# A change to a kernel

A Trainium2 kernel in raw Bass for eight cores. Each change is traced through the code before it is run; then its result is given, and at the end why.

## The inputs

From the reference program:

~~~python
D_MODEL = 1024
BATCH = 8
SEQ = 2048
DEPTH = 2
DEC_BATCH = 128
DEC_SEQ = 8
PAST_LEN = 16384
PAGE_SIZE = 128
MIX = D_MODEL
W_A = MIX // 4
W_B = MIX // 4
W_C = MIX // 4
W_D = MIX - W_A - W_B - W_C
K_A = 3
H_B = 4
DV = W_B // H_B
DK = DV // 2
GATE_RANK = 16
GATE_TAU = 16.0
GLA_CHUNK = 16
K_C = 31
H_D = 4
D_CHUNK = 128
D_FF = 4 * D_MODEL
ALPHA = (2 * DEPTH) ** 0.25
BETA = (8 * DEPTH) ** -0.25
LN_EPS = 1e-5
SEG = (3 * W_A, H_B * DK, H_B * DK, W_B, W_B, GATE_RANK, 2 * W_C, 2 * W_D)
IN_COLS = int(sum(SEG))
SPLIT_AT = tuple(int(s) for s in np.cumsum(SEG)[:-1])
kernel_name = 'hymba_style_conv_gla_conformer_gmlp_step'
def setup_inputs(seed: int = 0) -> dict:
    key = jax.random.key(seed)
    ks = jax.random.split(key, 32)
    def nrm(k, shape, s):
        return jax.random.normal(k, shape, jnp.float32) * s
    return {
        'x_prompt': nrm(ks[0], (BATCH, SEQ, D_MODEL), 1.0),
        'x_sample': nrm(ks[1], (DEC_BATCH, DEC_SEQ, D_MODEL), 1.0),
        'state_conv_a': nrm(ks[2], (DEPTH, DEC_BATCH, K_A - 1, W_A), 1.0),
        'state_gla': nrm(ks[3], (DEPTH, DEC_BATCH, H_B, DK, DV), 0.5),
        'state_conv_c': nrm(ks[4], (DEPTH, DEC_BATCH, K_C - 1, W_C), 0.5),
        'w_in': nrm(ks[5], (DEPTH, D_MODEL, IN_COLS), D_MODEL ** -0.5),
        'a_conv_w': nrm(ks[6], (DEPTH, K_A, W_A), K_A ** -0.5),
        'b_gate_w2': nrm(ks[7], (DEPTH, GATE_RANK, H_B * DK), GATE_RANK ** -0.5),
        'b_gate_b': nrm(ks[8], (DEPTH, H_B * DK), 0.01),
        'b_norm_g': 1.0 + nrm(ks[9], (DEPTH, W_B), 0.01),
        'c_conv_w': nrm(ks[10], (DEPTH, K_C, W_C), K_C ** -0.5),
        'c_conv_b': nrm(ks[11], (DEPTH, W_C), 0.01),
        'c_ln_g': 1.0 + nrm(ks[12], (DEPTH, W_C), 0.01),
        'c_ln_b': nrm(ks[13], (DEPTH, W_C), 0.01),
        'd_ln_g': 1.0 + nrm(ks[14], (DEPTH, W_D), 0.01),
        'd_ln_b': nrm(ks[15], (DEPTH, W_D), 0.01),
        'd_ws': nrm(ks[16], (DEPTH, H_D, D_CHUNK, D_CHUNK), D_CHUNK ** -0.5),
        'd_bs': 1.0 + nrm(ks[17], (DEPTH, H_D, D_CHUNK), 0.01),
        'w_out': nrm(ks[18], (DEPTH, MIX, D_MODEL), BETA * MIX ** -0.5),
        'ln1_g': 1.0 + nrm(ks[19], (DEPTH, D_MODEL), 0.01),
        'ln1_b': nrm(ks[20], (DEPTH, D_MODEL), 0.01),
        'w_ff1': nrm(ks[21], (DEPTH, D_MODEL, D_FF), D_MODEL ** -0.5),
        'w_ff2': nrm(ks[22], (DEPTH, D_FF, D_MODEL), BETA * D_FF ** -0.5),
        'ln2_g': 1.0 + nrm(ks[23], (DEPTH, D_MODEL), 0.01),
        'ln2_b': nrm(ks[24], (DEPTH, D_MODEL), 0.01),
    }
~~~

## The kernel

This version passes the check below. Parts that the changes do not touch are left out, as marked.

~~~python
import os
import numpy as np
import ml_dtypes
from contextlib import ExitStack
import concourse.bass as bass
import concourse.mybir as mybir
from concourse.bass_utils import run_bass_kernel_spmd
F32 = mybir.dt.float32
BF16 = mybir.dt.bfloat16
ALU = mybir.AluOpType
AF = mybir.ActivationFunctionType
AX = mybir.AxisListType
DEPTH = 2
ALPHA = float((2 * DEPTH) ** 0.25)
EPS = 1e-5
NCV = 77
GR = 64
ENGS = ("pe", "act", "dve", "pool", "sp")
NSB = 4
WCOLS = 4224
TABLES = {AF.Exp: {6}, AF.Ln: {6}, AF.Silu: {18}, AF.Tanh: {11, 18}, AF.Gelu_apprx_tanh: {11}}
def I(name, *a, **k):
    return lambda e: getattr(e, name)(*a, **k)
class Op:
    __slots__ = ("eng", "fns", "reads", "writes", "deps", "signal", "cnt", "dkey", "didx", "cost",
                 "lat", "nbytes", "key", "tab", "seq", "left", "succ", "ready", "order", "edges")
    def __init__(self, eng, fns, reads, writes, dkey, cost, lat, nbytes, tab):
        self.eng = eng
        self.fns = fns
        self.reads = reads
        self.writes = writes
        self.deps = []
        self.edges = []
        self.signal = False
        self.cnt = 0
        self.dkey = dkey
        self.didx = 0
        self.cost = cost
        self.lat = lat
        self.nbytes = nbytes
        self.tab = tab
        self.key = 0.0
        self.seq = 0
        self.left = 0
        self.succ = []
        self.ready = 0.0
        self.order = 0
class Prog:
    def __init__(self, nc):
        self.nc = nc
        self.all = []
        self.lw = {}
        self.rd = {}
        self.span = []
        self.cur = None
    def phase(self, start, length=1.0):
        self.cur = (start, length, [])
        self.span.append(self.cur)
    def add(self, eng, fns, reads=(), writes=(), dkey=None, cost=100.0, lat=60.0, nbytes=0, tab=None):
        ps_r = [r for r in reads if r[0] == "ps"]
        if ps_r:
            reads = [r for r in reads if r[0] != "ps"]
            writes = list(writes) + [r for r in ps_r if r not in writes]
        if not isinstance(fns, list):
            fns = [fns]
        op = Op(eng, fns, tuple(reads), tuple(writes), dkey, cost, lat, nbytes, tab)
        deps = []
        for r in op.reads:
            w = self.lw.get(r)
            if w is not None:
                deps.append(w)
        for w in op.writes:
            p = self.lw.get(w)
            if p is not None:
                deps.append(p)
            q = self.rd.get(w)
            if q:
                deps.extend(q)
        for r in op.reads:
            self.rd.setdefault(r, []).append(op)
        for w in op.writes:
            self.lw[w] = op
            self.rd[w] = []
        seen = set()
        for d in deps:
            if id(d) in seen or d is op:
                continue
            seen.add(id(d))
            op.deps.append(d)
        op.seq = len(self.all)
        self.all.append(op)
        self.cur[2].append(op)
        return op
    def pe(self, mms, reads=(), writes=()):
        cost = sum(c for _, c in mms)
        return self.add("pe", [f for f, _ in mms], reads, writes, cost=cost, lat=200.0)
    def act(self, fn, reads=(), writes=(), n=512, tab=None):
        return self.add("act", fn, reads, writes, cost=190.0 + 0.833 * n, lat=60.0, tab=TABLES.get(tab))
    def dve(self, fn, reads=(), writes=(), n=512, rate=1.04):
        return self.add("dve", fn, reads, writes, cost=130.0 + rate * n, lat=60.0)
    def pool(self, fn, reads=(), writes=(), n=64):
        return self.add("pool", fn, reads, writes, cost=800.0 + 2.3 * n, lat=60.0)
    def dma(self, q, out, in_, reads=(), writes=(), dkey=None, nbytes=65536, **kw):
        cost = 1300.0 if q == "pool" else 70.0
        return self.add(q, I("dma_start", out=out, in_=in_, **kw), reads, writes, dkey=(q, dkey), cost=cost,
                        lat=2000.0, nbytes=nbytes)
    def set_keys(self):
        for start, length, ops in self.span:
            tot = sum(o.cost for o in ops if o.eng == "pe") or 1.0
            cum = 0.0
            for o in ops:
                o.key = start + length * cum / tot
                if o.eng == "pe":
                    cum += o.cost
    def schedule(self):
        self.set_keys()
        for o in self.all:
            o.left = len(o.deps)
            o.succ = []
            o.ready = 0.0
        for o in self.all:
            for d in o.deps:
                d.succ.append(o)
        ready = {e: [] for e in ENGS}
        for o in self.all:
            if o.left == 0:
                ready[o.eng].append(o)
        free = {e: 0.0 for e in ENGS}
        out = {e: [] for e in ENGS}
        dma_free = 0.0
        table = None
        n = len(self.all)
        done = 0
        while done < n:
            be, bt = None, 1e18
            for e in ENGS:
                if ready[e]:
                    t = max(free[e], min(o.ready for o in ready[e]))
                    if t < bt:
                        be, bt = e, t
            best, bk = None, None
            for o in ready[be]:
                if o.ready <= bt:
                    k = o.key
                    if be == "act" and o.tab and table is not None and not (o.tab & table):
                        k += 0.08
                    if bk is None or (k, o.seq) < bk:
                        best, bk = o, (k, o.seq)
            o = best
            ready[be].remove(o)
            cost = o.cost
            if be == "act" and o.tab:
                if table is not None and (o.tab & table):
                    table = o.tab & table
                else:
                    cost += 1300.0
                    table = set(o.tab)
            end = bt + cost
            free[be] = end
            fin = end + o.lat
            if o.dkey is not None:
                s = max(end, dma_free)
                dma_free = s + o.nbytes / 220.0
                fin = dma_free + o.lat
            o.order = done
            done += 1
            out[be].append(o)
            for s in o.succ:
                s.ready = max(s.ready, fin)
                s.left -= 1
                if s.left == 0:
                    ready[s.eng].append(s)
        self.est = max(free.values())
        return out
    def finalize(self, stack):
        nc = self.nc
        self.ops = self.schedule()
        self.dkeys = {}
        for e in ENGS:
# ... lines 180 to 193 left out
        for e in ENGS:
# ... lines 195 to 199 left out
            self.esem[e] = stack.enter_context(nc.semaphore("sem_" + e))
        self.dsem = {}
        for i, k in enumerate(self.dkeys):
            self.dsem[k] = stack.enter_context(nc.semaphore("dsem%d" % i))
    def emit(self, block):
        emap = {"pe": "tensor", "act": "scalar", "dve": "vector", "pool": "gpsimd", "sp": "sync"}
        prog = self
        def mk(ename):
            def body(eng):
                waited = {}
                for op in prog.ops[ename]:
# ... lines 211 to 222 left out
                    for k, (s, v) in need.items():
                        if waited.get(k, 0) >= v:
                            continue
                        eng.wait_ge(s, v)
                        waited[k] = v
                    for f in op.fns:
# ... lines 229 to 233 left out
                if ename == "sp":
                    for k, lst in prog.dkeys.items():
                        v = 16 * len(lst)
                        if waited.get(("d", k), 0) < v:
                            eng.wait_ge(prog.dsem[k], v)
            return body
        for ename in ENGS:
# ... lines 241 to 243 left out
class Buf:
    def __init__(self, t, pstride, off, n, esz, ns, boff):
        self.t = t
        self.pstride = pstride
        self.off = off
        self.n = n
        self.esz = esz
        self.ns = ns
        self.boff = boff
    def k(self, lo=0, hi=None):
        if hi is None:
            hi = self.n
        b0 = self.boff + lo * self.esz
        b1 = self.boff + hi * self.esz
        return [(self.ns, g) for g in range(b0 // GR, (b1 - 1) // GR + 1)]
    def ap(self, off, dims, parts=128, p0=0):
        return bass.AP(self.t, p0 * self.pstride + self.off + off, [[self.pstride, parts]] + [list(d) for d in dims])
    def c(self, c0, n, parts=128, p0=0):
        return self.ap(c0, [[1, n]], parts, p0)
    def sub(self, lo, n):
        return Buf(self.t, self.pstride, self.off + lo, n, self.esz, self.ns, self.boff + lo * self.esz)
def mm(out, lhsT, rhs, n, start, stop, fp32=False, **kw):
    c = max(n, 56) / 2.4 + 2.5
    return (I("matmul", out, lhsT, rhs, start=start, stop=stop, **kw), c * 4 if fp32 else c)
def tr(out, in_, ident, n, fp32=False):
    c = max(n, 56) / 2.4 + 2.5
    return (I("transpose", out, in_, ident), c * 2 if fp32 else c)
def build_program():
    nc = bass.Bass("TRN2", target_bir_lowering=False)
    def din(name, shape, dt=F32):
        return nc.dram_tensor(name, shape, dt, kind="ExternalInput")
    def dout(name, shape):
        return nc.dram_tensor(name, shape, F32, kind="ExternalOutput")
    def dint(name, shape, dt):
        return nc.dram_tensor(name, shape, dt, kind="Internal")
# ... lines 279 to 311 left out
    xb2_d = dint("xb2", [NSB, 128, 8 * 640], BF16)
    def DAP(t, off, dims):
        return bass.AP(t, off, [list(d) for d in dims])
    st = ExitStack()
    with st:
        P = Prog(nc)
        def mk(name, n, dt):
            t = st.enter_context(nc.sbuf_tensor("s_" + name, [128, n], dt))
            esz = 4 if dt == F32 else 2
            return Buf(t, n, 0, n, esz, name, 0)
        NTX = 640
        xbM = mk("xbM", 8 * NTX, BF16)
        xbF = mk("xbF", 8 * NTX, BF16)
        ymix = mk("ymix", 8 * NTX, BF16)
        hbuf = mk("hbuf", 16 * NTX, BF16)
# ... lines 327 to 355 left out
        SCRB = 41 * 1024
        scr_t = st.enter_context(nc.sbuf_tensor("scr", [128, SCRB // 2], BF16))
        scr_h = {BF16: scr_t, F32: scr_t.bitcast(F32)}
        class Arena:
            def __init__(self, base):
                self.top = base
            def carve(self, n, dt):
                esz = 4 if dt == F32 else 2
                b0 = (self.top + 63) // 64 * 64
                self.top = b0 + n * esz
                assert self.top <= SCRB, ("scratch overflow", self.top)
                return Buf(scr_h[dt], SCRB // esz, b0 // esz, n, esz, "scr", b0)
        pst = st.enter_context(nc.psum_tensor("pst", [128, 4096], F32))
        pst_bf = pst.bitcast(BF16)
        class Bank:
            def __init__(self, i):
                self.f = Buf(pst, 4096, 512 * i, 512, 4, "ps", 2048 * i)
                self.b = Buf(pst_bf, 8192, 1024 * i, 1024, 2, "ps", 2048 * i)
                self.key = [("ps", i)]
            def c(self, c0, n, parts=128, p0=0):
                return self.f.c(c0, n, parts, p0)
            def ap(self, off, dims, parts=128, p0=0):
                return self.f.ap(off, dims, parts, p0)
            def k(self, *a):
                return self.key
        banks = [Bank(i) for i in range(8)]
        ctr = {"M": 0, "F": 0, "ev": 0}
        def mbank():
            ctr["M"] += 1
            return banks[ctr["M"] % 4]
        def fbank():
            ctr["F"] += 1
            return banks[4 + ctr["F"] % 4]
        def evac(out_ap, in_ap, reads, writes, n, eng=None):
            if eng is None:
                ctr["ev"] += 1
                eng = "act" if ctr["ev"] % 2 else "dve"
            if eng == "act":
                P.act(I("activation", out_ap, in_ap, AF.Copy), reads, writes, n)
            else:
                P.dve(I("tensor_copy", out_ap, in_ap), reads, writes, n)
        MT = [(0, 512), (512, 1024), (1024, 1552), (1552, 2064), (2064, 2576)]
        def w_src(l, ti):
            if ti < 5:
                c0, c1 = MT[ti]
                n = c1 - c0
                return DAP(win_d, l * 1024 * 2576 + c0, [[2576, 128], [128 * 2576, 8], [1, n]]), n
            ti -= 5
            if ti < 2:
                return DAP(wout_d, l * 1024 * 1024 + 512 * ti, [[1024, 128], [128 * 1024, 8], [1, 512]]), 512
            ti -= 2
            half, ti = divmod(ti, 8)
            if ti < 4:
                g = half * 4 + ti
                return DAP(wff1_d, l * 1024 * 4096 + 512 * g, [[4096, 128], [128 * 4096, 8], [1, 512]]), 512
            ti -= 4
            ch, part = divmod(ti, 2)
            row = half * 2048 + part * 1024
            return DAP(wff2_d, l * 4096 * 1024 + row * 1024 + ch * 512, [[1024, 128], [128 * 1024, 8], [1, 512]]), 512
        wcnt = {"M": 0, "F": 0}
        def w_load(kind, S, l, ti):
            ring = mring if kind == "M" else fring
            i = wcnt[kind] % len(ring)
            wcnt[kind] += 1
            slot = ring[i]
            src, n = w_src(l, ti)
            gi = l * 23 + ti
            img = DAP(wc_d, gi * 128 * WCOLS, [[WCOLS, 128], [1, 8 * n]])
            nb = 128 * 8 * n * 2
            if S == 0:
                P.dma("pool", slot.ap(0, [[n, 8], [1, n]]), src, [], slot.k(), dkey=(kind, i), nbytes=nb * 1.6)
                P.dma("sp", img, slot.c(0, 8 * n), slot.k(), [("wc", gi)], dkey=("st" + kind, i), nbytes=nb)
            else:
                P.dma("sp", slot.c(0, 8 * n), img, [("wc", gi)], slot.k(), dkey=(kind, i), nbytes=nb)
            return slot, n
        def cload(buf, src, q="sp", parts=128, dims=None):
            P.dma(q, buf.ap(0, dims if dims else [[1, buf.n]], parts=parts), src, [], buf.k(), dkey=("c", buf.ns))
        P.phase(-1.0, 0.5)
        cload(identb, ident_d.ap(), "pool")
        cload(cvec, DAP(cvec_d, 0, [[NCV, 128], [128 * NCV, 2], [1, NCV]]), dims=[[NCV, 2], [1, NCV]])
        cload(ident32, ident_d.ap())
        cload(gw2, DAP(gw2_d, 0, [[128, 16], [16 * 128, 2], [1, 128]]), parts=16, dims=[[128, 2], [1, 128]])
        cload(rmask, rmask_d.ap())
        cload(hm4, hm4_d.ap())
# ... lines 440 to 452 left out
        def d_consts(l):
            cload(dlng, DAP(dln_d, l * 512, [[0, 128], [1, 512]]))
            cload(dbias, DAP(dbt_d, l * 4 * 128 * 128, [[128, 128], [128 * 128, 4], [1, 128]]), dims=[[128, 4], [1, 128]])
            wst = Arena(36 * 1024).carve(8 * 128, F32)
            P.dma("sp", wst.ap(0, [[128, 8], [1, 128]]), DAP(dwst_d, l * 8 * 128 * 128, [[128, 128], [128 * 128, 8], [1, 128]]),
                  [], wst.k(), dkey=("c", "wst"), nbytes=1 << 19)
            P.dve(I("tensor_tensor", wsT.ap(0, [[128, 8], [1, 128]]), wst.ap(0, [[128, 8], [1, 128]]),
                    trilb.ap(0, [[0, 8], [1, 128]]), ALU.mult), wst.k() + trilb.k(), wsT.k(), 1024)
        def rsqrt_small(out_ap, var_ap, tmp, n, reads, writes):
            P.dve(I("tensor_scalar", tmp.c(0, n), var_ap, 1.0, EPS, ALU.mult, ALU.add), reads, tmp.k(0, n), n)
            P.pool(I("tensor_tensor", out_ap, tmp.c(0, n), cNH.c(0, n), ALU.pow), tmp.k(0, n) + cNH.k(), writes, n)
        def emit_M(S, l):
            has_s = S == NSB - 1
            nP = 512
            NT = nP + (128 if has_s else 0)
            NCH = NT // 128
            TT = [(0, 512, "p")] + ([(512, 128, "s")] if has_s else [])
            cv = lambda col: cvec.c(l * NCV + col, 1)
            def chs(t0, n):
                return range(t0 // 128, (t0 + n) // 128)
            def kx(t0, n):
                return [("xbM", c) for c in chs(t0, n)]
            def ky(part, t0, n):
                return [("ym", part, c) for c in chs(t0, n)]
            def mm_fm(wb, nco, cc0, ccn, t0, n, pb):
                P.pe([mm(pb.c(0, n, parts=ccn), wb.ap(kc * nco + cc0, [[1, ccn]]), xbM.c(kc * NT + t0, n), n,
                         kc == 0, kc == 7) for kc in range(8)], wb.k() + kx(t0, n), pb.k())
            def mm_tm(wb, nco, cc0, c, pb, o):
                P.pe([mm(pb.c(o, 256), xbM.c(kc * NT + c * 128, 128), wb.ap(kc * nco + cc0, [[1, 256]]), 256,
                         kc == 0, kc == 7) for kc in range(8)], wb.k() + kx(c * 128, 128), pb.k())
            def cview(buf, j, L, H, t0, n, kind, shift=0):
                if kind == "p":
                    return buf.ap(j * L + t0 + shift, [[1, n]])
                return buf.ap(j * L + H + nP + shift, [[H + 8, 16], [1, 8]])
            def kcv(buf, j, L, H, t0, n, kind, lo, hi):
                if kind == "p":
                    return buf.k(j * L + t0 + lo, j * L + t0 + n + hi)
                return buf.k(j * L + H + nP, j * L + H + nP + 16 * (H + 8))
            def tview(buf, base, n, kind):
                if kind == "p":
                    return buf.ap(base, [[1, n]])
                return buf.ap(base, [[8, 16], [1, 8]])
            if S == 0:
                for j in range(2):
                    P.dve(I("tensor_tensor", diagA.ap(j * 3 * 128, [[128, 3], [1, 128]]), ident32.ap(0, [[0, 3], [1, 128]]),
                            cvec.ap(l * NCV + j * 3, [[1, 3], [0, 128]]), ALU.mult), ident32.k() + cvec.k(),
                          diagA.k(j * 384, j * 384 + 384), 384)
            if l == 0:
                xin = [Arena(36 * 1024 + 2048 * i).carve(1024, BF16) for i in range(2)]
                for c in range(NCH):
                    s_ = xin[c % 2]
                    src = xs_d.ap() if c == 4 else DAP(xp_d, (S * 512 + c * 128) * 1024, [[1024, 128], [1, 1024]])
                    P.dma("pool", s_.c(0, 1024), src, [], s_.k(), dkey=("xin", c % 2), nbytes=1 << 18)
                    pb = mbank()
                    P.pe([tr(pb.b.c(fc * 128, 128), s_.c(fc * 128, 128), identb.c(0, 128), 128) for fc in range(8)],
                         s_.k() + identb.k(), pb.k())
                    evac(xbM.ap(c * 128, [[NT, 8], [1, 128]]), pb.b.ap(0, [[128, 8], [1, 128]]), pb.k(),
                         [("xbM", c)], 1024)
            else:
                P.dma("sp", xbM.c(0, 8 * NT), DAP(xb2_d, S * 128 * 5120, [[5120, 128], [1, 8 * NT]]),
                      [("xb2", S)], [("xbM", c) for c in range(5)], dkey="xbM", nbytes=128 * 16 * NT)
            if S == 0:
                d_consts(l)
            LA = 2 + nP + (160 if has_s else 0)
            ar = Arena(24 * 1024)
            ab32 = ar.carve(2 * NT, F32)
            ac32 = ar.carve(2 * NT, F32)
            gAb = ar.carve(2 * LA, BF16)
# ... lines 521 to 559 left out
            for j in range(2):
                for (t0, n, kind) in TT:
                    pb = mbank()
                    P.pe([mm(tview(pb.f, 0, n, kind), diagA.c((j * 3 + k) * 128, 128), cview(gAb, j, LA, 2, t0, n, kind, shift=k),
                             n, k == 0, k == 2) for k in range(3)],
                         diagA.k() + kcv(gAb, j, LA, 2, t0, n, kind, 0, 2), pb.k())
                    P.dve(I("tensor_tensor", ymix.c(j * NT + t0, n), pb.c(0, n), ab32.c(j * NT + t0, n), ALU.mult),
                          pb.k() + ab32.k(j * NT + t0, j * NT + t0 + n), ky(j, t0, n), n)
            if has_s:
                stg_a = ar.carve(256, F32)
                for j in range(2):
                    pb = mbank()
                    P.pe([tr(pb.c(0, 128, parts=34), gst.c(j * 34, 34), ident32.c(0, 128), 128, True)],
                         gst.k() + ident32.k(), pb.k())
                    P.act(I("activation", stg_a.c(j * 128, 128, parts=34), pb.c(0, 128, parts=34), AF.Copy),
                          pb.k(), stg_a.k(j * 128, j * 128 + 128), 128)
                P.dma("sp", DAP(nap_d, l * 512, [[256, 2], [1, 256]]), stg_a.c(0, 256, parts=2), stg_a.k(), [], dkey="nap")
                P.dma("sp", DAP(nas_d, l * 32 * 256, [[256, 32], [1, 256]]), stg_a.c(0, 256, parts=32, p0=2),
                      stg_a.k(), [], dkey="nas")
            w3, nco3 = w_load("M", S, l, 2)
# ... lines 580 to 650 left out
            def scores(c, kind):
                pa = mbank()
                P.pe([mm(pa.c(h * 128, 128), keTm.c(h * NT + c * 128, 128), qeT.c(c * 128, 128), 128, True, True) for h in range(4)],
                     keTm.k() + qeT.k(c * 128, c * 128 + 128), pa.k())
                mk_ = trilb if kind == "p" else sblkb
                t_, a_ = ta_[c % 2], attm[c % 2]
                P.act(I("activation", t_.c(0, 512), pa.c(0, 512), AF.Copy), pa.k(), t_.k())
                P.dve(I("tensor_tensor", a_.ap(0, [[128, 4], [1, 128]]), t_.ap(0, [[128, 4], [1, 128]]),
                        mk_.ap(0, [[0, 4], [1, 128]]), ALU.mult), t_.k() + mk_.k(), a_.k(), 512, 0.55)
                return a_
            def intra(po, o, c, a_):
                return [mm(po.c(o + h * 64, 64), a_.c(h * 128, 128), vtm.c(c * 256 + h * 64, 64), 64, False, h == 3,
                           skip_group_check=True) for h in range(4)]
            def finish(po, c, m, pi):
                sq, on = sq_[pi % 2], on_[pi % 2]
                s0 = 16 * (pi % 2)
                P.act(I("activation", sq.c(0, m * 256), po.c(0, m * 256), AF.Square), po.k(), sq.k(0, m * 256), m * 256)
                P.dve(I("tensor_reduce", ss.c(s0, m * 4), sq.ap(0, [[64, m * 4], [1, 64]]), AX.X, ALU.add),
                      sq.k(0, m * 256), ss.k(), m * 256)
                P.dve(I("tensor_scalar", ss.c(s0, m * 4), ss.c(s0, m * 4), 1.0 / 64.0, EPS, ALU.mult, ALU.add), ss.k(), ss.k(), 8)
                P.pool(I("tensor_tensor", ss.c(s0 + 8, m * 4), ss.c(s0, m * 4), cNH.c(0, m * 4), ALU.pow), ss.k() + cNH.k(), ss.k(), 8)
                P.dve(I("tensor_tensor", on.ap(0, [[64, m * 4], [1, 64]]), po.ap(0, [[64, m * 4], [1, 64]]),
                        ss.ap(s0 + 8, [[1, m * 4], [0, 64]]), ALU.mult), po.k() + ss.k(), on.k(0, m * 256), m * 256)
                pt = mbank()
                P.pe([tr(pt.b.c((j * m + i) * 128, 128), on.c(i * 256 + j * 128, 128), identb.c(0, 128), 128)
                      for j in range(2) for i in range(m)], on.k(0, m * 256) + identb.k(), pt.k())
                for j in range(2):
                    P.dve(I("scalar_tensor_tensor", ymix.c((2 + j) * NT + c * 128, m * 128), pt.b.c(j * m * 128, m * 128),
                            cv(7 + j), gsb.c(j * NT + c * 128, m * 128), ALU.mult, ALU.mult),
                          pt.k() + cvec.k() + gsb.k(j * NT + c * 128, j * NT + (c + m) * 128),
                          ky(2 + j, c * 128, m * 128), m * 128)
            kS = Sbd32.k(l * 256, l * 256 + 256)
            po = None
            for c in range(4):
                a_ = scores(c, "p")
                pd = mbank()
                P.pe([mm(pd.c(0, 256), ketm.c(c * 128, 128), vtm.c(c * 256, 256), 256, True, True)],
                     ketm.k(c * 128, c * 128 + 128) + vtm.k(c * 256, c * 256 + 256), pd.k())
                t1 = t1_[c % 2]
# ... lines 690 to 755 left out
            LC = 30 + nP + (16 * 38 if has_s else 0)
# ... lines 757 to 808 left out
            for (t0, n, kind) in TT:
# ... lines 810 to 826 left out
                inv = 1.0 / 256.0
                P.act(I("activation", mean.c(0, n), p1.c(0, n), AF.Copy, scale=inv), p1.k(), mean.k(), n)
                P.act(I("activation", msq.c(0, n), p1.c(0, n), AF.Square, scale=inv), p1.k(), msq.k(), n)
                P.dve(I("scalar_tensor_tensor", rstd.c(0, n), p2.c(0, n), inv, msq.c(0, n), ALU.mult, ALU.subtract),
                      p2.k() + msq.k(), rstd.k(), n)
                P.act(I("activation", rstd.c(0, n), rstd.c(0, n), AF.Ln, bias=cEPS.c(0, 1), scale=1.0), rstd.k() + cEPS.k(), rstd.k(), n, AF.Ln)
                P.act(I("activation", rstd.c(0, n), rstd.c(0, n), AF.Exp, scale=-0.5), rstd.k(), rstd.k(), n, AF.Exp)
                for j in range(2):
                    tmpn = sgt2[j]
                    P.dve(I("tensor_tensor", tmpn.c(0, n), cv32.c(j * 512, n), mean.c(0, n), ALU.subtract),
                          cv32.k(j * 512, j * 512 + n) + mean.k(), tmpn.k(), n)
                    P.dve(I("tensor_tensor", tmpn.c(0, n), tmpn.c(0, n), rstd.c(0, n), ALU.mult), tmpn.k() + rstd.k(), tmpn.k(), n)
                    P.act(I("activation", ymix.c((4 + j) * NT + t0, n), tmpn.c(0, n), AF.Silu, bias=cv(75 + j), scale=cv(73 + j)),
                          tmpn.k() + cvec.k(), ky(4 + j, t0, n), n, AF.Silu)
            if has_s:
                for j in range(2):
                    pb = mbank()
                    P.pe([tr(pb.c(0, 128, parts=30), cst.c(j * 158, 30), ident32.c(0, 128), 128, True)], cst.k() + ident32.k(), pb.k())
                    evac(stg_c.c(j * 128, 128, parts=30), pb.c(0, 128, parts=30), pb.k(), stg_c.k(j * 128, j * 128 + 128), 128, "act")
                    pb = mbank()
                    P.pe([tr(pb.c(0, 128), cst.c(j * 158 + 30, 128), ident32.c(0, 128), 128, True)], cst.k() + ident32.k(), pb.k())
                    evac(stg_c2.c(j * 128, 128), pb.c(0, 128), pb.k(), stg_c2.k(j * 128, j * 128 + 128), 128, "act")
                P.dma("sp", DAP(ncp_d, l * 30 * 256, [[256, 30], [1, 256]]), stg_c.c(0, 256, parts=30), stg_c.k(), [], dkey="ncp")
                for q in range(16):
                    P.dma("sp", DAP(ncs_d, l * 480 * 256 + q * 30 * 256 + 22 * 256, [[256, 8], [1, 256]]),
                          stg_c2.c(0, 256, parts=8, p0=8 * q), stg_c2.k(), [], dkey=("ncs", q))
            w5, nco5 = w_load("M", S, l, 4)
            ar = Arena(26 * 1024)
# ... lines 855 to 893 left out
            for pi, (c, m) in enumerate(pairs):
# ... lines 895 to 897 left out
                for j in range(2):
                    for i in range(m):
                        o = (j * m + i) * 128
                        for gg in range(2):
                            g = 2 * j + gg
                            mms.append(mm(pb.c(o, 128), vvm.c((c + i) * 512 + g * 128 - 64 * gg, 128),
                                          wsT.c((kd * 4 + g) * 128, 128), 128, gg == 0, gg == 1))
                P.pe(mms, vvm.k(c * 512, (c + m) * 512) + wsT.k(), pb.k())
                P.dve(I("tensor_tensor", ftm.ap(0, [[m * 128, 2], [128, m], [1, 128]]), pb.ap(0, [[m * 128, 2], [128, m], [1, 128]]),
                        dbias.ap((kd * 2) * 128, [[128, 2], [0, m], [1, 128]]), ALU.add),
                      pb.k() + dbias.k(), ftm.k(0, m * 256), m * 256)
                P.dve(I("tensor_tensor", ymix.ap(6 * NT + c * 128, [[NT, 2], [1, m * 128]]), ftm.ap(0, [[m * 128, 2], [1, m * 128]]),
                        u16.ap(c * 128, [[NT, 2], [1, m * 128]]), ALU.mult), ftm.k(0, m * 256) + u16.k(),
                      ky(6, c * 128, m * 128) + ky(7, c * 128, m * 128), m * 256)
        def emit_F(S, l):
            has_s = S == NSB - 1
            NT = 512 + (128 if has_s else 0)
            NCH = NT // 128
            TT = [(0, 512)] + ([(512, 128)] if has_s else [])
            def chs(t0, n):
                return range(t0 // 128, (t0 + n) // 128)
            def lnload(which):
                P.dma("sp", lng.c(0, 2048), DAP(lnv_d, (l * 4 + 2 * which) * 1024, [[0, 128], [1, 2048]]), [], lng.k(),
                      dkey="lng", nbytes=1 << 20)
            def ln(c, last):
                f = fst.sub(c * 24, 24)
                P.dve(I("bn_aggr", f.c(12, 2), f.c(0, 12)), f.k(), f.k(), 50)
                rsqrt_small(f.c(14, 1), f.c(13, 1), f.sub(15, 1), 1, f.k(), f.k())
                a = acc[c]
                P.dve(I("scalar_tensor_tensor", a.c(0, 1024), a.c(0, 1024), f.c(12, 1), lng.c(0, 1024), ALU.subtract, ALU.mult),
# ... lines 928 to 931 left out
                    return
                cb = castb[c % 2]
                P.act(I("activation", cb.c(0, 1024), a.c(0, 1024), AF.Copy), a.k(), cb.k(), 1024)
                pb = fbank()
                P.pe([tr(pb.b.c(fc * 128, 128), cb.c(fc * 128, 128), identb.c(0, 128), 128) for fc in range(8)],
                     cb.k() + identb.k(), pb.k())
                evac(xbF.ap(c * 128, [[NT, 8], [1, 128]]), pb.b.ap(0, [[128, 8], [1, 128]]), pb.k(), [("xbF", c)], 1024, "act")
            def gid(c):
                return 16 if c == 4 else S * 4 + c
            for c in range(NCH):
                if l == 0:
                    src = xs_d.ap() if c == 4 else DAP(xp_d, (S * 512 + c * 128) * 1024, [[1024, 128], [1, 1024]])
                    rk = []
                else:
                    src = DAP(x2_d, gid(c) * 128 * 1024, [[1024, 128], [1, 1024]])
                    rk = [("x2", gid(c))]
                P.dma("sp", acc[c].c(0, 1024), src, rk, acc[c].k(), dkey=("acc", c), nbytes=1 << 19)
            lnload(0)
            wo = [w_load("F", S, l, 5 + i)[0] for i in range(2)]
            for c in range(NCH):
                for ch in range(2):
                    pb = fbank()
                    P.pe([mm(pb.c(0, 512), ymix.c(kc * NT + c * 128, 128), wo[ch].c(kc * 512, 512), 512, kc == 0, kc == 7)
                          for kc in range(8)], wo[ch].k() + [("ym", p, c) for p in range(8)], pb.k())
                    a = acc[c].sub(ch * 512, 512)
                    P.dve(I("scalar_tensor_tensor", a.c(0, 512), a.c(0, 512), ALPHA, pb.c(0, 512), ALU.mult, ALU.add),
                          a.k() + pb.k(), a.k(), 512)
                    P.dve(I("bn_stats", fst.c(c * 24 + ch * 6, 6), a.c(0, 512)), a.k(), fst.k(c * 24, c * 24 + 24), 512)
                ln(c, False)
            for half in range(2):
                for g in range(4):
                    wf, _ = w_load("F", S, l, 7 + half * 8 + g)
                    for cc in range(4):
                        hc = g * 4 + cc
                        for (t0, n) in TT:
                            pb = fbank()
                            P.pe([mm(pb.c(0, n), wf.c(kc * 512 + cc * 128, 128), xbF.c(kc * NT + t0, n), n, kc == 0, kc == 7)
                                  for kc in range(8)], wf.k() + [("xbF", c) for c in chs(t0, n)], pb.k())
                            hk = [("h", hc, c) for c in chs(t0, n)]
                            s_ = sring[hc % 2]
                            P.act(I("activation", s_.c(0, n), pb.c(0, n), AF.Relu), pb.k(), s_.k(), n)
                            if hc % 3 == 2:
                                P.act(I("activation", hbuf.c(hc * NT + t0, n), s_.c(0, n), AF.Square), s_.k(), hk, n)
                            else:
                                P.dve(I("tensor_tensor", hbuf.c(hc * NT + t0, n), s_.c(0, n), s_.c(0, n), ALU.mult), s_.k(), hk, n)
                if half == 1:
                    lnload(1)
                for ch in range(2):
                    w2 = [w_load("F", S, l, 7 + half * 8 + 4 + ch * 2 + i)[0] for i in range(2)]
                    for c in range(NCH):
                        pb = fbank()
                        P.pe([mm(pb.c(0, 512), hbuf.c(hc * NT + c * 128, 128), w2[hc // 8].c((hc % 8) * 512, 512), 512,
                                 hc == 0, hc == 15) for hc in range(16)],
                             w2[0].k() + w2[1].k() + [("h", hc, c) for hc in range(16)], pb.k())
                        a = acc[c].sub(ch * 512, 512)
                        P.dve(I("scalar_tensor_tensor", a.c(0, 512), a.c(0, 512), ALPHA if half == 0 else 1.0, pb.c(0, 512),
                                ALU.mult, ALU.add), a.k() + pb.k(), a.k(), 512)
                        if half == 1:
                            P.dve(I("bn_stats", fst.c(c * 24 + ch * 6, 6), a.c(0, 512)), a.k(), fst.k(c * 24, c * 24 + 24), 512)
                            if ch == 1:
                                ln(c, l == 1)
                                if l == 1:
                                    dst = ys_d.ap() if c == 4 else DAP(yp_d, (S * 512 + c * 128) * 1024, [[1024, 128], [1, 1024]])
                                    P.dma("sp", dst, acc[c].c(0, 1024), acc[c].k(), [], dkey=("y", c), nbytes=1 << 19)
                                else:
                                    P.dma("sp", DAP(x2_d, gid(c) * 128 * 1024, [[1024, 128], [1, 1024]]), acc[c].c(0, 1024),
                                          acc[c].k(), [("x2", gid(c))], dkey=("x2", c), nbytes=1 << 19)
            if l == 0:
                P.dma("sp", DAP(xb2_d, S * 128 * 5120, [[5120, 128], [1, 8 * NT]]), xbF.c(0, 8 * NT),
                      [("xbF", c) for c in range(NCH)], [("xb2", S)], dkey="xb2", nbytes=128 * 16 * NT)
        order = [(S, l) for l in range(DEPTH) for S in range(NSB)]
        P.phase(0.0)
        emit_M(*order[0])
        for i, (S, l) in enumerate(order):
            P.phase(i + 1.0)
            emit_F(S, l)
            if i + 1 < len(order):
                P.phase(i + 1.0)
                emit_M(*order[i + 1])
        P.finalize(st)
        with nc.Block() as block:
# ... lines 1013 to 1031 left out
    def fm(v, nchunk):
        return np.asarray(v, np.float32).reshape(nchunk, 128).T
# ... lines 1034 to 1050 left out
def _dbt(inp):
    bs = np.asarray(inp["d_bs"], np.float32)
    out = np.zeros((2, 2, 2, 128, 128), np.float32)
    for l in range(2):
        for j in range(2):
            for gg in range(2):
                out[l, 0, j, 64 * gg:64 * gg + 64, :] = bs[l, 2 * j + gg][None, :]
                out[l, 1, j, 64 * gg:64 * gg + 64, :] = np.tile(bs[l, 2 * j + gg, :8], 16)[None, :]
    return np.ascontiguousarray(out.reshape(8, 128, 128))
def _dwst(inp):
    ws = np.asarray(inp["d_ws"], np.float32)
    out = np.zeros((2, 2, 4, 128, 128), np.float32)
    out[:, 0] = ws.transpose(0, 1, 3, 2)
    blk = ws[:, :, :8, :8].transpose(0, 1, 3, 2)
    for q in range(16):
        out[:, 1, :, 8 * q:8 * q + 8, 8 * q:8 * q + 8] = blk
    return np.ascontiguousarray(out.reshape(16, 128, 128))
_NC_CACHE = {}
# ... lines 1069 to 1090 left out
def kernel(**inp):
# ... lines 1092 to 1097 left out
    R = res.results
# ... lines 1099 to 1110 left out
~~~

## The check

Each version is built for the chip and then run in the instruction-level simulator with its race detector on. The run must end, and the outputs must be finite and agree with the reference within bounds. A version can fail by a data race, a semaphore race, a deadlock, NaN or inf, wrong values, a read of memory that it has not written, or a refusal by the build. The simulator fills memory that was never written with NaN and refuses most reads of bytes that still belong to an earlier tile. The race detector takes semaphore waits and drains, with what follows from them, as order. Queue order serves between TensorE's matmuls and transposes, except in the row-tile case below; on another engine it does not order a compute instruction's write after an earlier compute instruction's read, whatever the distance. It also counts as data races, when nothing orders them, two engines on one PSUM bank and 32-partition quadrant, reads included; two matmuls from different row tiles of one tiling mode into one bank and quadrant; and two Pool instructions in which different Q7 cores both read or both write the same 16 partitions, the cores being counted from each operand's start partition. A wait on an engine's compute instruction covers its earlier compute instructions. Most reads of SBUF or PSUM bytes last written under another tensor's name are refused, padding included.

## Change 1, to the kernel above

~~~diff
--- before.py
+++ after.py
@@ -23,7 +23,7 @@
     return lambda e: getattr(e, name)(*a, **k)
 class Op:
     __slots__ = ("eng", "fns", "reads", "writes", "deps", "signal", "cnt", "dkey", "didx", "cost",
-                 "lat", "nbytes", "key", "tab", "seq", "left", "succ", "ready", "order", "edges")
+                 "lat", "nbytes", "key", "tab", "seq", "left", "succ", "ready", "order", "edges", "beg", "fin")
     def __init__(self, eng, fns, reads, writes, dkey, cost, lat, nbytes, tab):
         self.eng = eng
         self.fns = fns
@@ -105,13 +105,25 @@
         return self.add(q, I("dma_start", out=out, in_=in_, **kw), reads, writes, dkey=(q, dkey), cost=cost,
                         lat=2000.0, nbytes=nbytes)
     def set_keys(self):
+        tot = {}
         for start, length, ops in self.span:
-            tot = sum(o.cost for o in ops if o.eng == "pe") or 1.0
+            tot[start] = tot.get(start, 0.0) + sum(o.cost for o in ops if o.eng == "pe")
+        base, t = {}, 0.0
+        for w in sorted(tot):
+            base[w] = t
+            t += tot[w]
+        for start, length, ops in self.span:
+            mine = sum(o.cost for o in ops if o.eng == "pe") or 1.0
             cum = 0.0
             for o in ops:
-                o.key = start + length * cum / tot
+                o.key = base[start] + length * tot[start] * cum / mine
                 if o.eng == "pe":
                     cum += o.cost
+        for o in reversed(self.all):
+            for d in o.deps:
+                k = o.key - d.cost - d.lat
+                if k < d.key:
+                    d.key = k
     def schedule(self):
         self.set_keys()
         for o in self.all:
@@ -143,7 +155,7 @@
                 if o.ready <= bt:
                     k = o.key
                     if be == "act" and o.tab and table is not None and not (o.tab & table):
-                        k += 0.08
+                        k += 8000.0
                     if bk is None or (k, o.seq) < bk:
                         best, bk = o, (k, o.seq)
             o = best
@@ -156,12 +168,14 @@
                     cost += 1300.0
                     table = set(o.tab)
             end = bt + cost
+            o.beg = bt
             free[be] = end
             fin = end + o.lat
             if o.dkey is not None:
                 s = max(end, dma_free)
-                dma_free = s + o.nbytes / 220.0
+                dma_free = s + o.nbytes / 300.0
                 fin = dma_free + o.lat
+            o.fin = fin
             o.order = done
             done += 1
             out[be].append(o)
@@ -414,6 +428,8 @@
             return DAP(wff2_d, l * 4096 * 1024 + row * 1024 + ch * 512, [[1024, 128], [128 * 1024, 8], [1, 512]]), 512
         wcnt = {"M": 0, "F": 0}
         def w_load(kind, S, l, ti):
+            if kind == "M" and S == 0 and l == 0 and ti != 2 and ti != 3:
+                kind = "F"
             ring = mring if kind == "M" else fring
             i = wcnt[kind] % len(ring)
             wcnt[kind] += 1
@@ -423,7 +439,7 @@
             img = DAP(wc_d, gi * 128 * WCOLS, [[WCOLS, 128], [1, 8 * n]])
             nb = 128 * 8 * n * 2
             if S == 0:
-                P.dma("pool", slot.ap(0, [[n, 8], [1, n]]), src, [], slot.k(), dkey=(kind, i), nbytes=nb * 1.6)
+                P.dma("pool", slot.ap(0, [[n, 8], [1, n]]), src, [], slot.k(), dkey=(kind, i), nbytes=nb * 2)
                 P.dma("sp", img, slot.c(0, 8 * n), slot.k(), [("wc", gi)], dkey=("st" + kind, i), nbytes=nb)
             else:
                 P.dma("sp", slot.c(0, 8 * n), img, [("wc", gi)], slot.k(), dkey=(kind, i), nbytes=nb)
@@ -475,10 +491,10 @@
             def ky(part, t0, n):
                 return [("ym", part, c) for c in chs(t0, n)]
             def mm_fm(wb, nco, cc0, ccn, t0, n, pb):
-                P.pe([mm(pb.c(0, n, parts=ccn), wb.ap(kc * nco + cc0, [[1, ccn]]), xbM.c(kc * NT + t0, n), n,
+                P.pe([mm(pb.c(0, n, parts=ccn), wb.ap(kc * nco + cc0, [[1, ccn]]), xbM.c(kc * NTX + t0, n), n,
                          kc == 0, kc == 7) for kc in range(8)], wb.k() + kx(t0, n), pb.k())
             def mm_tm(wb, nco, cc0, c, pb, o):
-                P.pe([mm(pb.c(o, 256), xbM.c(kc * NT + c * 128, 128), wb.ap(kc * nco + cc0, [[1, 256]]), 256,
+                P.pe([mm(pb.c(o, 256), xbM.c(kc * NTX + c * 128, 128), wb.ap(kc * nco + cc0, [[1, 256]]), 256,
                          kc == 0, kc == 7) for kc in range(8)], wb.k() + kx(c * 128, 128), pb.k())
             def cview(buf, j, L, H, t0, n, kind, shift=0):
                 if kind == "p":
@@ -498,18 +514,21 @@
                             cvec.ap(l * NCV + j * 3, [[1, 3], [0, 128]]), ALU.mult), ident32.k() + cvec.k(),
                           diagA.k(j * 384, j * 384 + 384), 384)
             if l == 0:
-                xin = [Arena(36 * 1024 + 2048 * i).carve(1024, BF16) for i in range(2)]
+                if S == 0:
+                    xin = [hbuf.sub(1024 * i, 1024) for i in range(4)]
+                else:
+                    xin = [Arena(36 * 1024 + 2048 * i).carve(1024, BF16) for i in range(2)]
                 for c in range(NCH):
-                    s_ = xin[c % 2]
+                    s_ = xin[c % len(xin)]
                     src = xs_d.ap() if c == 4 else DAP(xp_d, (S * 512 + c * 128) * 1024, [[1024, 128], [1, 1024]])
-                    P.dma("pool", s_.c(0, 1024), src, [], s_.k(), dkey=("xin", c % 2), nbytes=1 << 18)
+                    P.dma("pool", s_.c(0, 1024), src, [], s_.k(), dkey=("xin", c % len(xin)), nbytes=1 << 18)
                     pb = mbank()
                     P.pe([tr(pb.b.c(fc * 128, 128), s_.c(fc * 128, 128), identb.c(0, 128), 128) for fc in range(8)],
                          s_.k() + identb.k(), pb.k())
-                    evac(xbM.ap(c * 128, [[NT, 8], [1, 128]]), pb.b.ap(0, [[128, 8], [1, 128]]), pb.k(),
+                    evac(xbM.ap(c * 128, [[NTX, 8], [1, 128]]), pb.b.ap(0, [[128, 8], [1, 128]]), pb.k(),
                          [("xbM", c)], 1024)
             else:
-                P.dma("sp", xbM.c(0, 8 * NT), DAP(xb2_d, S * 128 * 5120, [[5120, 128], [1, 8 * NT]]),
+                P.dma("sp", xbM.ap(0, [[NTX, 8], [1, NT]]), DAP(xb2_d, S * 128 * 5120, [[5120, 128], [NT, 8], [1, NT]]),
                       [("xb2", S)], [("xbM", c) for c in range(5)], dkey="xbM", nbytes=128 * 16 * NT)
             if S == 0:
                 d_consts(l)
@@ -563,7 +582,7 @@
                     P.pe([mm(tview(pb.f, 0, n, kind), diagA.c((j * 3 + k) * 128, 128), cview(gAb, j, LA, 2, t0, n, kind, shift=k),
                              n, k == 0, k == 2) for k in range(3)],
                          diagA.k() + kcv(gAb, j, LA, 2, t0, n, kind, 0, 2), pb.k())
-                    P.dve(I("tensor_tensor", ymix.c(j * NT + t0, n), pb.c(0, n), ab32.c(j * NT + t0, n), ALU.mult),
+                    P.dve(I("tensor_tensor", ymix.c(j * NTX + t0, n), pb.c(0, n), ab32.c(j * NT + t0, n), ALU.mult),
                           pb.k() + ab32.k(j * NT + t0, j * NT + t0 + n), ky(j, t0, n), n)
             if has_s:
                 stg_a = ar.carve(256, F32)
@@ -675,7 +694,7 @@
                 P.pe([tr(pt.b.c((j * m + i) * 128, 128), on.c(i * 256 + j * 128, 128), identb.c(0, 128), 128)
                       for j in range(2) for i in range(m)], on.k(0, m * 256) + identb.k(), pt.k())
                 for j in range(2):
-                    P.dve(I("scalar_tensor_tensor", ymix.c((2 + j) * NT + c * 128, m * 128), pt.b.c(j * m * 128, m * 128),
+                    P.dve(I("scalar_tensor_tensor", ymix.c((2 + j) * NTX + c * 128, m * 128), pt.b.c(j * m * 128, m * 128),
                             cv(7 + j), gsb.c(j * NT + c * 128, m * 128), ALU.mult, ALU.mult),
                           pt.k() + cvec.k() + gsb.k(j * NT + c * 128, j * NT + (c + m) * 128),
                           ky(2 + j, c * 128, m * 128), m * 128)
@@ -836,7 +855,7 @@
                     P.dve(I("tensor_tensor", tmpn.c(0, n), cv32.c(j * 512, n), mean.c(0, n), ALU.subtract),
                           cv32.k(j * 512, j * 512 + n) + mean.k(), tmpn.k(), n)
                     P.dve(I("tensor_tensor", tmpn.c(0, n), tmpn.c(0, n), rstd.c(0, n), ALU.mult), tmpn.k() + rstd.k(), tmpn.k(), n)
-                    P.act(I("activation", ymix.c((4 + j) * NT + t0, n), tmpn.c(0, n), AF.Silu, bias=cv(75 + j), scale=cv(73 + j)),
+                    P.act(I("activation", ymix.c((4 + j) * NTX + t0, n), tmpn.c(0, n), AF.Silu, bias=cv(75 + j), scale=cv(73 + j)),
                           tmpn.k() + cvec.k(), ky(4 + j, t0, n), n, AF.Silu)
             if has_s:
                 for j in range(2):
@@ -906,7 +925,7 @@
                 P.dve(I("tensor_tensor", ftm.ap(0, [[m * 128, 2], [128, m], [1, 128]]), pb.ap(0, [[m * 128, 2], [128, m], [1, 128]]),
                         dbias.ap((kd * 2) * 128, [[128, 2], [0, m], [1, 128]]), ALU.add),
                       pb.k() + dbias.k(), ftm.k(0, m * 256), m * 256)
-                P.dve(I("tensor_tensor", ymix.ap(6 * NT + c * 128, [[NT, 2], [1, m * 128]]), ftm.ap(0, [[m * 128, 2], [1, m * 128]]),
+                P.dve(I("tensor_tensor", ymix.ap(6 * NTX + c * 128, [[NTX, 2], [1, m * 128]]), ftm.ap(0, [[m * 128, 2], [1, m * 128]]),
                         u16.ap(c * 128, [[NT, 2], [1, m * 128]]), ALU.mult), ftm.k(0, m * 256) + u16.k(),
                       ky(6, c * 128, m * 128) + ky(7, c * 128, m * 128), m * 256)
         def emit_F(S, l):
@@ -935,7 +954,7 @@
                 pb = fbank()
                 P.pe([tr(pb.b.c(fc * 128, 128), cb.c(fc * 128, 128), identb.c(0, 128), 128) for fc in range(8)],
                      cb.k() + identb.k(), pb.k())
-                evac(xbF.ap(c * 128, [[NT, 8], [1, 128]]), pb.b.ap(0, [[128, 8], [1, 128]]), pb.k(), [("xbF", c)], 1024, "act")
+                evac(xbF.ap(c * 128, [[NTX, 8], [1, 128]]), pb.b.ap(0, [[128, 8], [1, 128]]), pb.k(), [("xbF", c)], 1024, "act")
             def gid(c):
                 return 16 if c == 4 else S * 4 + c
             for c in range(NCH):
@@ -951,7 +970,7 @@
             for c in range(NCH):
                 for ch in range(2):
                     pb = fbank()
-                    P.pe([mm(pb.c(0, 512), ymix.c(kc * NT + c * 128, 128), wo[ch].c(kc * 512, 512), 512, kc == 0, kc == 7)
+                    P.pe([mm(pb.c(0, 512), ymix.c(kc * NTX + c * 128, 128), wo[ch].c(kc * 512, 512), 512, kc == 0, kc == 7)
                           for kc in range(8)], wo[ch].k() + [("ym", p, c) for p in range(8)], pb.k())
                     a = acc[c].sub(ch * 512, 512)
                     P.dve(I("scalar_tensor_tensor", a.c(0, 512), a.c(0, 512), ALPHA, pb.c(0, 512), ALU.mult, ALU.add),
@@ -965,22 +984,22 @@
                         hc = g * 4 + cc
                         for (t0, n) in TT:
                             pb = fbank()
-                            P.pe([mm(pb.c(0, n), wf.c(kc * 512 + cc * 128, 128), xbF.c(kc * NT + t0, n), n, kc == 0, kc == 7)
+                            P.pe([mm(pb.c(0, n), wf.c(kc * 512 + cc * 128, 128), xbF.c(kc * NTX + t0, n), n, kc == 0, kc == 7)
                                   for kc in range(8)], wf.k() + [("xbF", c) for c in chs(t0, n)], pb.k())
                             hk = [("h", hc, c) for c in chs(t0, n)]
                             s_ = sring[hc % 2]
                             P.act(I("activation", s_.c(0, n), pb.c(0, n), AF.Relu), pb.k(), s_.k(), n)
                             if hc % 3 == 2:
-                                P.act(I("activation", hbuf.c(hc * NT + t0, n), s_.c(0, n), AF.Square), s_.k(), hk, n)
+                                P.act(I("activation", hbuf.c(hc * NTX + t0, n), s_.c(0, n), AF.Square), s_.k(), hk, n)
                             else:
-                                P.dve(I("tensor_tensor", hbuf.c(hc * NT + t0, n), s_.c(0, n), s_.c(0, n), ALU.mult), s_.k(), hk, n)
+                                P.dve(I("tensor_tensor", hbuf.c(hc * NTX + t0, n), s_.c(0, n), s_.c(0, n), ALU.mult), s_.k(), hk, n)
                 if half == 1:
                     lnload(1)
                 for ch in range(2):
                     w2 = [w_load("F", S, l, 7 + half * 8 + 4 + ch * 2 + i)[0] for i in range(2)]
                     for c in range(NCH):
                         pb = fbank()
-                        P.pe([mm(pb.c(0, 512), hbuf.c(hc * NT + c * 128, 128), w2[hc // 8].c((hc % 8) * 512, 512), 512,
+                        P.pe([mm(pb.c(0, 512), hbuf.c(hc * NTX + c * 128, 128), w2[hc // 8].c((hc % 8) * 512, 512), 512,
                                  hc == 0, hc == 15) for hc in range(16)],
                              w2[0].k() + w2[1].k() + [("h", hc, c) for hc in range(16)], pb.k())
                         a = acc[c].sub(ch * 512, 512)
@@ -997,7 +1016,7 @@
                                     P.dma("sp", DAP(x2_d, gid(c) * 128 * 1024, [[1024, 128], [1, 1024]]), acc[c].c(0, 1024),
                                           acc[c].k(), [("x2", gid(c))], dkey=("x2", c), nbytes=1 << 19)
             if l == 0:
-                P.dma("sp", DAP(xb2_d, S * 128 * 5120, [[5120, 128], [1, 8 * NT]]), xbF.c(0, 8 * NT),
+                P.dma("sp", DAP(xb2_d, S * 128 * 5120, [[5120, 128], [NT, 8], [1, NT]]), xbF.ap(0, [[NTX, 8], [1, NT]]),
                       [("xbF", c) for c in range(NCH)], [("xb2", S)], dkey="xb2", nbytes=128 * 16 * NT)
         order = [(S, l) for l in range(DEPTH) for S in range(NSB)]
         P.phase(0.0)
~~~

### Trace

1. Hunks in diff order.
   - `Op.__slots__` gains `"beg", "fin"`.
   - `set_keys` rescales keys to PE nanoseconds and lowers a producer's key below its consumer's.
   - The table penalty becomes `8000.0`; `o.beg` and `o.fin` are stored; the DMA model rate becomes 300.
   - `w_load` sends M tiles other than 2 and 3 of S=0, l=0 to `fring`; one `nbytes` figure changes.
   - `mm_fm` and `mm_tm` read `xbM` at stride `NTX` (640) instead of `NT`.
   - `xin` for S=0 becomes four pieces of `hbuf`, with dkeys `("xin", 0..3)`.
   - The `xbM` evacuation and the `xb2` load use stride 640.
   - `ymix` writes of parts 0-7, the `xbF` evacuation, `ymix` reads, `xbF` reads, `hbuf` writes and reads, and the `xb2` store all use stride 640.

2. Slots and fields. `o.beg = bt` and `o.fin = fin` are assigned in `schedule`; both names stand in `__slots__`, so neither assignment raises an error.

3. `set_keys`. Phases are (-1, 0.5), (0, 1), then F and M pairs at 1, 2, ... up to 8. `tot` sums both members of a pair and `mine` keeps each one's own PE cost. For phase -1 `tot` may be 0, `mine` falls back to 1.0, and the key is `base[-1]` = 0. No division by zero arises. In the backward loop, `reversed(self.all)` meets every consumer before its producers, since deps point to earlier ops. Could a changed key break a dependency or form a cycle? `schedule` appends an op only after `s.left == 0`, and `out` lists follow that order on every engine, so every dependency precedes its consumer in one global order. Keys only choose among ready ops. `8000.0` and `300.0` act the same way.

4. Ring change. `MT` widths are 512, 512, 528, 512, 512. Tile 2 (528 columns, 8*528 = 4224 elements) stays in `mring`; tiles 0, 1 and 4 take 4096 elements, the same as every F tile (`return ..., 512`). So they fit whatever already fits in `fring`.
   - Does the ring wrap before a tile's last reader is traced? F counts are 0, 1, 2 for tiles 0, 1, 4, then `wo` at 3 and 4. The F ring holds at least two slots at once by `wo = [...]`. With only two, tile 4 would replace tile 0 (columns 0-511, part of branch A's 768), whose use lies before `w3`. Tile 1 ends at column 1024 with q and k, consumed before `scores`. `w5` comes after branch C.
   - M counts 0 and 1 take tiles 2 and 3. Tile 2 carries v, the output gate and the gate rank; it is replaced no earlier than before.
   - Overwrites are ordered by `slot.k()`: the load writes it, matmuls read it through `wb.k()`, and the image store reads it. `img` keeps its address by `gi`, not by kind, and S>0 reads it through `("wc", gi)`. Tile contents in `wc_d` therefore agree.
   - Semaphores: key `("pool", ("F", i))` counts loads of one slot, chained by that slot's own keys; `("sp", ("stF", i))` likewise, since each later store needs a reload that waits for the previous store.

5. `xbM` stride. Writers: the evacuation at `c*128` with `[[NTX, 8], [1, 128]]`, and the l=1 load with `[[NTX, 8], [1, NT]]`. Readers: `kc * NTX + c * 128` and `kc * NTX + t0`. For S=0, kc=7, t0=0: elements 4480-4991. For S=3, kc=7, c=4: 4480+512 up to 5119, the last of 8*640 = 5120. Key `("xbM", c)` now names the same bytes for every S, whereas a stride that varied between 512 and 640 did not give that. Readers in unprinted branch lines that index `xbM` directly cannot be checked; the printed helpers serve the projections.

6. `xb2`. Store: DRAM `[[5120, 128], [NT, 8], [1, NT]]` from `xbF.ap(0, [[NTX, 8], [1, NT]])`. Load: same DRAM pattern into `xbM`. For S=0 the DRAM row is 8*512 = 4096 elements of 5120; for S=3, 5120. Shapes [128, 8, NT] match on both sides. The SBUF partition comes from dim 0 with step 5120, as the Trainium skill requires for DMA patterns. The store skips columns 512-639 for S<3, so it reads only chunks written by `ln`. Nothing unwritten is read.

7. `ymix`. Branch A writes parts 0, 1; `finish` parts 2+j; C parts 4+j; D `6 * NTX` with step `NTX`. All eight use 640, and the output projection reads `kc * NTX + c * 128`. Right-hand operands `gsb`, `u16`, `ab32` keep stride NT, matching their unchanged keys and allocation.

8. `xbF` and `hbuf`. `xbF` is written and read at 640. `hbuf` is written at `hc * NTX + t0` and read at `hc * NTX + c * 128`; hc=15, t0=512, n=128 ends at 10240 = 16*640. In bounds.

9. `xin` inside `hbuf`. Pieces lie at elements 0, 1024, 2048, 3072 up to 4095, keyed `("hbuf", g)`, while branch F keys the same bytes `("h", hc, c)`. Does anything order the first `hbuf` write after the PE reads of `xin`? The direct dependency is absent. The chain: transpose c reads `s_` → evacuation → `("xbM", c)` → projections → `("ym", p, c)` → `wo` matmul → `acc` → `ln` → `("xbF", c)` → F matmul over chunks 0-3 → `s_` Relu → `hbuf`. Each link is a tracked dependency, and the first write needs all four xbF chunks through `for c in chs(t0, n)`. So write follows read by semaphore on every schedule. Later code never writes `xin` there, since `if S == 0` sits under `l == 0`. Name refusal does not arise: one tensor, `s_hbuf`. The DMA casts from the Pool queue, as the skill asks for casts.

10. The `xin` semaphores. `("pool", ("xin", 0))` now serves the S=0 DMA into `hbuf` and the S=1 DMA into scratch 36-38 KiB. Those destinations differ, so the old byte chain between them is gone. Can the S=1 DMA increment while PE still waits for 16? Its byte dependencies are the last users of scratch 36-38 KiB. `wst` (36-40 KiB) alone would not order it after the transposes. Branch D carves from `Arena(26 * 1024)`, with `vvm` (4096 bytes), `u16`, `ftm` and norm buffers; branch A from 24 KiB reaches 34824 bytes after `gAb`, with further carves unprinted. Any such op touching one granule of each piece derives from `xbM`, hence from the PE transposes. Whether those arenas pass 36 and 38 KiB for S=0 lies in unprinted lines; SCRB of 41 KiB suggests that some arena nears the top. If they fall short, a shared semaphore would be exposed. This remains open, not shown.

11. Names `("xin", 2)` and `("xin", 3)` add two semaphores; 256 exist per core. S=1..3 use only indices 0 and 1, and S=3's c=2 and c=4 reuse piece 0 under its scratch keys, in order.

12. Weighing. Stride changes agree pairwise, ring slots fit, and scheduling keeps every dependency. The riskiest new access is `xin` in `hbuf`, closed by `wf.k() + [("xbF", c) for c in chs(t0, n)]` at the end of the chain. The residual doubt is the `xin` semaphore shared by S=0 and S=1, which a scratch overlap would order. The forecast is that the version passes; failing that, a semaphore race.

Verdict before the run: it passes the check (chance of passing: 80 in 100).

### Result

The version passed the check. It also gave the right result on a Trainium2 chip.

## Why change 1 passed

A near version failed with a data race:

~~~text
RaceCondition: Single-core race (core 0)
WRITE(s_ymix) without proper synchronization with prior op READ(s_ymix) which is PE instruction #3859, but this WRITE is only synchronized with PE instructions through #3842.
Prior Instruction I-4345 :  PE Matmult out=[dt.float32@pst_set+3072:[[4096, 128], [1, 512]]] in=[dt.bfloat16@s_fr2_set:[[4096, 128], [1, 512]], dt.bfloat16@s_ymix_set+512:[[5120, 128], [1, 128]]] start_tensor_calc=True stop_tensor_calc=False tile_size=(128, 128) tile_position=(0, 0) 
[cut]
~~~

From that version to this one (the hunks that bear on the fault; 10 others are left out):

~~~diff
--- before.py
+++ after.py
@@ -583,5 +583,5 @@
                              n, k == 0, k == 2) for k in range(3)],
                          diagA.k() + kcv(gAb, j, LA, 2, t0, n, kind, 0, 2), pb.k())
-                    P.dve(I("tensor_tensor", ymix.c(j * NT + t0, n), pb.c(0, n), ab32.c(j * NT + t0, n), ALU.mult),
+                    P.dve(I("tensor_tensor", ymix.c(j * NTX + t0, n), pb.c(0, n), ab32.c(j * NT + t0, n), ALU.mult),
                           pb.k() + ab32.k(j * NT + t0, j * NT + t0 + n), ky(j, t0, n), n)
             if has_s:
@@ -971,5 +971,5 @@
                 for ch in range(2):
                     pb = fbank()
-                    P.pe([mm(pb.c(0, 512), ymix.c(kc * NT + c * 128, 128), wo[ch].c(kc * 512, 512), 512, kc == 0, kc == 7)
+                    P.pe([mm(pb.c(0, 512), ymix.c(kc * NTX + c * 128, 128), wo[ch].c(kc * 512, 512), 512, kc == 0, kc == 7)
                           for kc in range(8)], wo[ch].k() + [("ym", p, c) for p in range(8)], pb.k())
                     a = acc[c].sub(ch * 512, 512)
~~~

The easiest place to break is `ymix`, when S=3, l=0 (640 tokens) is followed by S=0, l=1 (512 tokens). Dependencies are tracked by keys `("ym", part, c)`, not bytes, so one key must always mean the same bytes. This rule comes from `Prog.add`.

The message's read starts at element 512 with `start_tensor_calc=True`, so kc is 0 and c is 4: S=3, elements 512-639, key `("ym", 0, 4)`. Under `j * NT` with NT=512, the next block's branch A write for j=1 covers 512-1023 under keys `("ym", 1, 0..3)`. The keys share nothing, so that write, by the code the first after the read to reach 512-639 (the message's line for it is cut), had no tracked dependency on the c=4 read. The message's write was synchronized only through PE #3842, while the read is #3859.

`ymix.c(j * NTX + t0, n)` moves it to 640-1151, clear of that read; `kc * NTX + c * 128` reads at the same stride.

The unchanged kernel has the same aliasing. There the write's wait on its own convolution matmul probably covered the earlier `ymix` reads, because PE order put them first (inferred from its pass; its schedule is not printed). The new `set_keys` order likely withdraws that accident. The skill's overview calls unsynced concurrent access a real hazard, so the near version could corrupt results on a chip (not run).

The trace in hindsight. The forecast was right, but the real risk was only brushed. Step 5 gave the deciding fact for `xbM` ("names the same bytes for every S"); step 7 checked `ymix` addresses without asking which keys order a 512-token block after a 640-token one. Step 3's check covers tracked dependencies only.

One step is false. Step 3, "F and M pairs at 1, 2, ... up to 8": phases 1 to 7 hold pairs, and 8 holds only `emit_F`, since `if i + 1 < len(order)` fails at i=7.

Step 10 rested on left-out carves; the simulator pass closes its semaphore doubt for the built schedule. Step 4's two-slot case looks moot: the near version's message names `s_fr2`, which suggests a third slot. Step 9's chain holds.

To carry over. When a change reorders a schedule whose dependencies are tracked by symbolic keys, check that each key names the same bytes in every block size; a stride that varies with the block can leave a write unordered after an earlier read.
